# A change to a kernel

A Trainium2 kernel in raw Bass. Each change is traced through the code before it is run; then its result is given, and at the end why.

## The inputs

From the reference program:

~~~python
D_MODEL = 1024
BATCH = 1
SEQ = 512
DEPTH = 1
DEC_BATCH = 8
DEC_SEQ = 1
PAST_LEN = 1024
PAGE_SIZE = 128
LRU_WIDTH = D_MODEL
LRU_BLOCKS = 16
LRU_BLOCK = LRU_WIDTH // LRU_BLOCKS
CONV_W = 4
LRU_C = 8.0
N_HEADS = 16
N_KV = 4
GROUP = N_HEADS // N_KV
HEAD_DIM = 64
WINDOW = 128
NEG_INF = -1e30
N_GROUPS = 4
EXPERTS_PER_GROUP = 8
N_EXPERTS = N_GROUPS * EXPERTS_PER_GROUP
TOP_K = 2
EXPERT_FF = D_MODEL // 2
MOE_BLOCK = 128
ALPHA = (2 * DEPTH) ** 0.25
BETA = (8 * DEPTH) ** -0.25
LN_EPS = 1e-5
SPLITS = (LRU_WIDTH, LRU_WIDTH, N_HEADS * HEAD_DIM, N_KV * HEAD_DIM, N_KV * HEAD_DIM, D_MODEL, D_MODEL)
IN_WIDTH = sum(SPLITS)
kernel_name = "hawk_swa_sink_hiermoe_deepnorm_step"
~~~

The reference program's inputs, by name, type and shape:

~~~text
x_prompt: float32 [1, 512, 1024]
x_sample: float32 [8, 1, 1024]
cache_k: float32 [8, 128, 4, 64]
cache_v: float32 [8, 128, 4, 64]
state_conv: float32 [8, 3, 1024]
state_lru_h: float32 [8, 1024]
w_in: float32 [1024, 5632]
b_in: float32 [5632]
w_conv: float32 [4, 1024]
b_conv: float32 [1024]
w_rg: float32 [16, 64, 64]
b_rg: float32 [16, 64]
w_ig: float32 [16, 64, 64]
b_ig: float32 [16, 64]
lru_lambda: float32 [1024]
sinks: float32 [16]
w_lru_out: float32 [1024, 1024]
w_attn_out: float32 [1024, 1024]
w_o: float32 [1024, 1024]
ln1_g: float32 [1024]
ln1_b: float32 [1024]
w_group: float32 [1024, 4]
b_group: float32 [4]
w_router: float32 [1024, 32]
b_router: float32 [32]
w_gate: float32 [32, 1024, 512]
w_up: float32 [32, 1024, 512]
w_down: float32 [32, 512, 1024]
ln2_g: float32 [1024]
ln2_b: float32 [1024]
~~~

## The kernel

This version passes the check below. Parts that the changes do not touch are left out, as marked.

~~~python
from contextlib import ExitStack
import concourse.bass as bass
from concourse import mybir
F32 = mybir.dt.float32
F32R = mybir.dt.float32r
BF16 = mybir.dt.bfloat16
U32 = mybir.dt.uint32
I32 = mybir.dt.int32
ALU = mybir.AluOpType
ACT = mybir.ActivationFunctionType
AX = mybir.AxisListType
P = 128
D = 1024
KT = D // P
# ... lines 15 to 18 left out
TT = 5
ROWS = [P, P, P, P, NS]
CONV = 4
NQ, NKV, GRP, HD, WIN = 16, 4, 4, 64, 128
NB = SEQ // WIN
NG, EPG = 4, 8
NE = NG * EPG
NL = NG + NE
ALPHA = 2.0 ** 0.25
EPS = 1e-5
BIG = 1e30
CAP = 64
NOV = 16
NBLK = NE + NOV
FARAWAY = 8192
# ... lines 34 to 42 stand in the diff
         + [("q", i) for i in range(8)] + [("ly", i) for i in range(8)]
         + [("gl", i) for i in range(4)] + [("lo", i) for i in range(4)]
         + [("gl", i) for i in range(4, 8)] + [("lo", i) for i in range(4, 8)]
         + [("ga", i) for i in range(4)] + [("ao", i) for i in range(4)]
         + [("ga", i) for i in range(4, 8)] + [("ao", i) for i in range(4, 8)]
         + [("wo", i) for i in range(8)])
NT = len(TILES)
FIRST = {kind: min(t for t in range(NT) if TILES[t][0] == kind) for kind in dict(TILES)}
W_IN_COL = {"lx": 0, "ly": D, "q": 2 * D, "k": 3 * D, "v": 3 * D + 256, "gl": 3 * D + 512, "ga": 4 * D + 512}
BROW = {"lx": 0, "ly": 8, "q": 16, "k": 24, "v": 26, "gl": 28, "ga": 36}
R_WCONV, R_BCONV, R_BRG, R_BIG, R_LAM, R_G1, R_B1, NVEC = 44, 76, 84, 92, 100, 108, 116, 124
# ... lines 54 to 95 left out
def build(nc, A, O):
    ctx = ExitStack()
    with ctx:
        base = 16512
        def at(name, shape, dt, off):
            return nc.alloc_sbuf_tensor_at(name, shape, dt, offset=base + off)
        def sem(name):
            return ctx.enter_context(nc.semaphore(name))
# ... lines 104 to 106 left out
        oE, oF, oG, oH, oI, oJ = 126720, 139840, 148224, 172800, 189184, 205568
# ... lines 108 to 118 left out
        xrow = [at(f"xrow{n}", [P, D], F32, oC + 4096 * n) for n in range(TT)]
        vec = at("vec", [NVEC, P], F32, oC + 4096 * 5)
        st = at("st", [32, D], F32, oC + 4096 * 6)
# ... lines 122 to 133 left out
        oc = at("oc", [XPW - SEQ, D], F32, oF)
        qz = at("qz", [P, 16, 32], F32, oF)
        oh = at("oh", [NS + 1, D], F32, oF + 4096)
        sg = at("sg", [P, 4, T], F32, oF)
        raw = [at(f"raw{n}", [P, KT, 256], F32, oG + 8192 * n) for n in range(3)]
        rawL = [at(f"rawL{n}", [P, KT, 256], F32R, oG + 8192 * n) for n in range(3)]
        wh = [at(f"wh{n}", [P, KT, P], F32R, oH + 4096 * n) for n in range(AHEAD + 1)]
# ... lines 141 to 168 left out
        zn = [at(f"zn{n}", [P, D], F32, oG + 4096 * n) for n in range(TT)]
# ... lines 170 to 176 left out
        g8 = at("g8", [P, 2, 4], F32, oK + 2752)
        b8 = at("b8", [P, 2, 4], F32, oK + 2784)
# ... lines 179 to 181 left out
        ro = [oH]
# ... lines 183 to 207 left out
        hot = rt("hot", [P, 2, TT, NE])
        hotB = rt("hotB", [P, TT, NE], BF16)
        cum = rt("cum", [P, 4, NE])
        ov16 = rt("ov16", [P, NOV, NE])
        bkE = rt("bkE", [P, 2 * TT, NBLK])
        assert ro[0] <= oI
        tabG = at("tabG", [P, NBLK], U32, oK + 3040)
        tabD = at("tabD", [P, NBLK], U32, oK + 3232)
        tabW = at("tabW", [P, NBLK], F32, oK + 3424)
        ovT = at("ovT", [P, NOV + 1], I32, oK + 3616)
        ovf = at("ovf", [P, NOV + 1], F32, oK + 3712)
# ... lines 219 to 232 stand in the diff
        y_out = [at(f"yout{n}", [P, D], F32, 3 * SLOT + 12288 + 4096 * n) for n in range(2)]
        xr2 = [at(f"xr2{n}", [P, D], F32, 6 * SLOT + 4096 * n) for n in range(TT)]
        ln2G = at("ln2G", [P, D], F32, oI)
        ln2B = at("ln2B", [P, D], F32, oI + 4096)
        lnG = at("lnG", [P, D], F32, oI + 8192)
        lnB = at("lnB", [P, D], F32, oI + 12288)
        pair = [ctx.enter_context(nc.psum_tensor(f"ps{n}", [P, 2, 512], F32)) for n in range(4)]
        flat = [p[:, :, :].rearrange("p a b -> p (a b)") for p in pair]
        bank = [pair[n // 2][:, n % 2, :] for n in range(8)]
        x1_half = nc.dram_tensor("x1_half", [2 * T, 512], F32, kind="Internal").ap()
        ff_half = nc.dram_tensor("ff_half", [4 * T, 512], F32, kind="Internal").ap()
        x1_rows = x1_half.rearrange("(t h) n -> t (h n)", h=2)
        ff_rows = ff_half.rearrange("(k t h) n -> k t (h n)", k=2, h=2)
        s_vec, s_st, s_wg, s_snk, s_snr = sem("vec_loaded"), sem("state_loaded"), sem("gate_w_loaded"), sem("sinks_loaded"), sem("row_sinks_loaded")
        s_x = [sem(f"token_tile_loaded{n}") for n in range(TT)]
# ... lines 248 to 281 left out
        s_mg = sem("merged")
        s_ln = sem("ln1_loaded")
        s_zx = sem("residual_placed")
        s_wrg = sem("router_sums")
        s_zt, s_zc, s_lg = sem("z_T"), sem("z_copied"), sem("logits")
        s_mix, s_z, s_sd = sem("sum_ready"), sem("ln_stats"), sem("ln_root")
        s_x1 = sem("x1_ready")
        s_x1o = sem("x1_stored")
        s_rd, s_re = sem("route_differences"), sem("route_exps")
        s_hot, s_pre, s_oh10, s_tab, s_tabc, s_tabo = sem("one_hots"), sem("ranks"), sem("slot_one_hots"), sem("tables"), sem("tables_kept"), sem("overflow_table")
# ... lines 292 to 299 stand in the diff
        s_yp, s_ye = sem("block_out"), sem("block_out_scaled")
        s_ov = {n: sem("ov_" + n) for n in ("w", "ix", "g", "xt", "xe", "gu", "ge", "gt", "sg", "h1", "h", "y", "ye", "sc", "free")}
        s_l2 = sem("ln2_loaded")
        s_xr, s_xw = sem("x1_again"), sem("x1_whole")
        s_nr, s_nz, s_y2, s_y3 = sem("ln_factors"), sem("ln2_normal"), sem("ln2_scaled"), sem("y_ready")
        s_yo = [sem(f"y_stored{n}") for n in range(2)]
        d_c, p_c = sem("dve_order"), sem("pool_order")
        block = ctx.enter_context(nc.Block())
        def dmas(hc):
            return {"q": 4, "ao": 4}.get(TILES[2 * hc][0], 1)
        def raw_full(t):
            hc = t // 2
            return s_raw[hc % 3], 16 * sum(dmas(n) for n in range(hc % 3, hc + 1, 3))
        def emptied(t):
            who = LAST[TILES[t][0]]
            n = sum(LAST[TILES[m][0]] == who for m in range(t + 1))
            return (s_eva if who == "act" else s_evd), n
        def wcol(t, buf):
            return buf[(t // 2) % 3][:, :, (t % 2) * P:(t % 2 + 1) * P]
        def whi(t):
            return wh[t % (AHEAD + 1)][:, :, :]
        def halves(ap):
            return ap.rearrange("p (a b) -> p a b", a=2)
        def sample_cols(ap):
            return ap[:, XS:XCW:CONV]
        NUNIT = len(_UNITS)
# ... lines 326 to 333 stand in the diff
            w_in = A["w_in"].rearrange("(k p) n -> p k n", p=P)
            w_q = A["w_in"][:, 2 * D:3 * D].rearrange("(k p) (P a m) -> p k P a m", p=P, P=2, a=2)
            w_lo = A["w_lru_out"].rearrange("(k p) n -> p k n", p=P)
            w_ao = A["w_attn_out"].rearrange("(P a h c) n -> P a c h n", P=2, a=2, h=4)
            w_o = A["w_o"].rearrange("(k p) n -> p k n", p=P)
            def half_chunk(hc):
                kind, i = TILES[2 * hc]
                dst, s = raw[hc % 3], s_raw[hc % 3]
                if hc >= 3:
                    sp.wait_ge(s_proj, 2 * (hc - 3) + 2)
                if kind == "q":
                    p2, m = i // 4, (i % 4) // 2
                    for a in range(2):
                        for h in range(2):
                            sp.dma_start(dst[:, :, h * P + a * HD:h * P + (a + 1) * HD],
                                         w_q[:, :, p2, a, m * P + h * HD:m * P + (h + 1) * HD]).then_inc(s, 16)
                elif kind == "ao":
                    for p2 in range(2):
                        for a in range(2):
                            sp.dma_start(dst[a * HD:(a + 1) * HD, 4 * p2:4 * p2 + 4, :],
                                         w_ao[p2, a, :, :, i * P:i * P + 256]).then_inc(s, 16)
                else:
                    w = {"lo": w_lo, "wo": w_o}.get(kind, w_in)
                    c = W_IN_COL.get(kind, 0) + i * P
                    sp.dma_start(dst[:, :, :], w[:, :, c:c + 256]).then_inc(s, 16)
# ... lines 359 to 364 left out
            bq = A["b_in"][2 * D:3 * D].rearrange("(P a h c) -> P a h c", P=2, a=2, h=4)
# ... lines 366 to 372 left out
            sp.dma_start(vec[R_BIG:R_LAM, :], A["b_ig"].rearrange("(k a) c -> k (a c)", a=2)).then_inc(s_vec, 16)
            sp.dma_start(vec[R_LAM:R_G1, :], A["lru_lambda"].rearrange("(k c) -> k c", c=P)).then_inc(s_vec, 16)
            sp.dma_start(vec[R_G1:R_B1, :], A["ln1_g"].rearrange("(k c) -> k c", c=P)).then_inc(s_vec, 16)
            sp.dma_start(vec[R_B1:NVEC, :], A["ln1_b"].rearrange("(k c) -> k c", c=P)).then_inc(s_vec, 16)
            sp.dma_start(st[0:24, :], A["state_conv"].rearrange("b j d -> (b j) d")).then_inc(s_st, 16)
            sp.dma_start(st[24:32, :], A["state_lru_h"]).then_inc(s_st, 16)
            half_chunk(1)
            sp.wait_ge(s_cst, 2)
            for dst, src in ((wrg, A["w_rg"]), (wig, A["w_ig"])):
                blocks = src.rearrange("(k a) i j -> a i k j", a=2)
# ... lines 383 to 391 stand in the diff
                        sp.dma_start(dst[:, 4 * n:4 * n + 4, :].rearrange("p j f -> p (j f)"), src).then_inc(signal, 16)
                else:
                    src = A["w_down"][bass.ds(e, 1), :, :].rearrange("e (p j) d -> p (e j d)", p=P)
                    sp.dma_start(dst[:, :, :].rearrange("p a b -> p (a b)"), src).then_inc(signal, 16)
# ... lines 396 to 402 stand in the diff
                    sp.dma_start(rb[:, 0:NG], A["b_group"].rearrange("(a n) -> a n", a=1).to_broadcast([P, NG])).then_inc(s_ln, 16)
                    sp.dma_start(rb[:, NG:], A["b_router"].rearrange("(a n) -> a n", a=1).to_broadcast([P, NE])).then_inc(s_ln, 16)
                    sp.dma_start(g8[:, :, :], A["ln1_g"].rearrange("(h p q) -> p h q", h=2, q=4)).then_inc(s_ln, 16)
# ... lines 406 to 442 stand in the diff
                sp.dma_start(xr2[n][0:ROWS[n], :], rows(x1_rows, n)).then_inc(s_xr, 16)
            sp.wait_ge(s_tabo, 1)
            n_over = sp.value_load(ovT[0:1, NOV:NOV + 1], min_val=0, max_val=NOV)
            with sp.If(n_over > 0):
                with sp.Fori(0, NOV) as i:
# ... lines 448 to 457 stand in the diff
            for m, n in enumerate(ORDER):
                if m < TT - 1:
                    sp.wait_ge(s_y3, m + 1)
                else:
                    sp.wait_ge(s_y2, TT)
                dst = O["y_prompt"][0, n * P:(n + 1) * P, :] if n < 4 else O["y_sample"][:, 0, :]
                sp.dma_start(dst, y_out[m % 2][0:ROWS[n], :]).then_inc(s_yo[m % 2], 16)
            sp.wait_ge(s_yo[0], 48)
            sp.wait_ge(s_yo[1], 32)
            sp.wait_ge(s_kv_out, 64)
# ... lines 468 to 471 left out
        def _(pool):
            gp = nc.gpsimd
# ... lines 474 to 480 left out
            gp.memset(wrg[:, :, :], 0.0).then_inc(s_cst, 1)
            gp.memset(wig[:, :, :], 0.0).then_inc(s_cst, 1)
            link(gp.memset(ident[:, :], 0.0))
            gp.affine_select(out=ident[:, :], in_=ident[:, :], compare_op=ALU.not_equal, fill=1.0, base=0,
                             pattern=[[-1, P]], channel_multiplier=1).then_inc(s_cst, 1)
            gp.memset(xp[:, :, 0:3], 0.0).then_inc(s_cst, 1)
            link(gp.memset(epsT[:, 0:1], EPS))
            gp.memset(epsT[:, 1:2], 4.0 * EPS).then_inc(s_cst, 1)
            link(gp.memset(mask[:, :], 0.0))
            link(gp.affine_select(out=mask[:, :], in_=mask[:, :], compare_op=ALU.is_gt, fill=-BIG * 8, base=0,
                                  pattern=[[1, 256]], channel_multiplier=-1))
            gp.affine_select(out=mask[:, :], in_=mask[:, :], compare_op=ALU.is_ge, fill=-BIG * 8, base=WIN,
                             pattern=[[-1, 256]], channel_multiplier=1).then_inc(s_cst, 1)
            link(gp.memset(sks[:, :], 0.0))
# ... lines 495 to 519 left out
            gp.memset(qz[:, :, :], 0.0).then_inc(s_qz, 1)
# ... lines 521 to 524 left out
            for i in range(8):
                if i == 3:
                    pool.wait_ge(s_mg, 8)
                gp.tensor_tensor(zT[:, i, :], xTh[:, i, :].bitcast(F32), xTl[:, i, :].bitcast(F32), ALU.add).then_inc(s_zx, 1)
            pool.wait_ge(s_proj, NT)
            gp.iota(io4[:, :], [[1, NG]], base=0, channel_multiplier=0, allow_small_or_imprecise_dtypes=True).then_inc(s_rcst, 1)
            gp.iota(io32[:, :], [[1, NE]], base=0, channel_multiplier=0, allow_small_or_imprecise_dtypes=True).then_inc(s_rcst, 1)
            gp.iota(io128[:, :].rearrange("p (a b) -> p a b", a=2), [[0, 2], [1, CAP]], base=0, channel_multiplier=0,
                    allow_small_or_imprecise_dtypes=True).then_inc(s_rcst, 1)
            gp.iota(io48[:, :], [[1, NBLK]], base=0, channel_multiplier=0, allow_small_or_imprecise_dtypes=True).then_inc(s_rcst, 1)
            gp.iota(tokv[:, :, 0:1], [[0, 2], [0, 1]], base=2 * (T - P) - FARAWAY, channel_multiplier=2,
                    allow_small_or_imprecise_dtypes=True).then_inc(s_rcst, 1)
            gp.iota(tokv[:, :, 1:TT], [[0, 2], [2 * P, TT - 1]], base=-FARAWAY, channel_multiplier=2,
                    allow_small_or_imprecise_dtypes=True).then_inc(s_rcst, 1)
            link(gp.memset(tri[:, :], 1.0))
            link(gp.affine_select(out=tri[:, :], in_=tri[:, :], compare_op=ALU.is_gt, fill=0.0, base=0,
                                  pattern=[[1, P]], channel_multiplier=-1))
            gp.tensor_copy(triB[:, :], tri[:, :]).then_inc(s_rcst, 1)
            gp.memset(oneB[:, :], 1.0).then_inc(s_rcst, 1)
            link(gp.memset(valid[:, :], 1.0))
            gp.affine_select(out=valid[:, 0:1], in_=valid[:, 0:1], compare_op=ALU.is_ge, fill=0.0, base=NS - P,
                             pattern=[[0, 1]], channel_multiplier=1).then_inc(s_rcst, 1)
            pool.wait_ge(s_rcst, 9)
            gp.memset(off[0:CAP, :], float(FARAWAY)).then_inc(s_rcst, 1)
            pool.wait_ge(s_rcst, 10)
            gp.memset(off[CAP:P, :], float(FARAWAY + 1)).then_inc(s_rcst, 1)
            for m, n in enumerate(ORDER):
                pool.wait_ge(s_x1, m + 1)
# ... lines 553 to 559 stand in the diff
                pool.indirect_dma_start(out=dst[:, :], out_offset=None, in_=x1_half,
                                        in_offset=bass.IndirectOffsetOnAxis(ap=index[:, 0:1], axis=0),
                                        bounds_check=2 * T - 1, oob_is_err=False).then_inc(signal, 16)
            def store(src, index, signal):
# ... lines 564 to 603 stand in the diff
                    gp.tensor_copy(idG[0][:, :], tabG[:, bass.ds(i + NE, 1)]).then_inc(s_ov["ix"], 1)
                    gp.tensor_copy(idD[0][:, :], tabD[:, bass.ds(i + NE, 1)]).then_inc(s_ov["ix"], 1)
                    pool.wait_ge(s_ov["ix"], i * 2 + 2)
                    turn()
                    fetch(xg[0], idG[0], s_ov["g"])
                    pool.wait_ge(s_ov["ye"], i + 1)
                    turn()
                    store(ys[0], idD[0], s_ov["sc"])
                    pool.wait_ge(s_ov["sc"], i * 16 + 16)
                    pool.sem_inc(s_ov["free"], 1)
            for m, n in enumerate(ORDER[:-1]):
# ... lines 615 to 621 left out
                gp.tensor_tensor(y_out[m % 2][0:r, :], z2[m % 3][0:r, :], ln2B[0:r, :], ALU.add).then_inc(s_y3, 1)
        @block.tensor
        def _(pe):
# ... lines 625 to 696 left out
            def scores(u, hh):
# ... lines 698 to 711 left out
                for h2 in range(2):
                    for par in range(2):
                        half = slice(par * HD, (par + 1) * HD)
                        last = mm(pair[2][:, par, h2 * 256 + lo:h2 * 256 + 256], qT[half, 4 * p2 + 2 * hh + h2, n * P:(n + 1) * P],
                                  kT[half, p2, (n - 1) * P + lo:(n + 1) * P], start=True, stop=True)
# ... lines 717 to 849 left out
            for n in range(TT):
                mm(bank[7][:, n * NE:(n + 1) * NE], triB[:, :], hotB[:, n, :], start=True, stop=(n == 0))
                for m in range(n):
                    mm(bank[7][:, n * NE:(n + 1) * NE], oneB[:, :], hotB[:, m, :], start=False, stop=(m == n - 1))
            for m in range(TT):
                last = mm(bank[7][:, TT * NE:(TT + 1) * NE], oneB[:, :], hotB[:, m, :], start=(m == 0), stop=(m == TT - 1))
            last.then_inc(s_pre, 1)
            for m in range(2 * TT):
                if m % TT == 0:
                    pe.wait_ge(s_oh10, m // TT + 1)
# ... lines 860 to 882 stand in the diff
                    start, stop = half == 0 and q == 0, half == 1 and q == 3
# ... lines 884 to 929 stand in the diff
                with pe.Fori(0, NOV) as i:
                    pe.wait_ge(s_ov["free"], i + 1)
                    pe.wait_ge(s_ov["g"], i * 16 + 16)
                    transpose_x(xg[0], s_ov["xt"])
                    pe.wait_ge(s_ov["xe"], i * 2 + 2)
                    pe.wait_ge(s_ov["w"], i * 80 + 80)
                    product_gu(bank[1], xt[0], slot[0], 0)
                    product_gu(bank[1], xt[0], slot[1], 1).then_inc(s_ov["gu"], 1)
                    pe.wait_ge(s_ov["ge"], i + 1)
                    transpose_gu(gu[0], s_ov["gt"])
                    pe.wait_ge(s_ov["h"], i + 1)
                    product_down(bank[5], hT[0], slot[2], s_ov["y"])
            for m, n in enumerate(ORDER):
# ... lines 943 to 946 left out
                if m == 2:
                    pe.wait_ge(s_ye, NE)
# ... lines 949 to 955 left out
        def _(act):
            sc = nc.scalar
            for n in range(TT):
                r = ROWS[n]
                act.wait_ge(s_xT, n + 1)
                sc.activation(xTh[:, :, n * P:n * P + r], flat[n % 2].rearrange("p (k c) -> p k c", k=KT)[:, :, 0:r],
                              ACT.Copy).then_inc(s_xh, 1)
            def w_hi(t):
# ... lines 964 to 966 left out
                sc.activation(whi(t), wcol(t, raw), ACT.Copy).then_inc(s_hi, 1)
            def read_tile(t):
# ... lines 969 to 992 left out
                elif kind == "ly":
# ... lines 994 to 998 left out
                    sc.activation(y2[:, :], y2[:, :], ACT.Tanh, scale=0.7978845608028654).then_inc(s_yt, 1)
                elif kind in ("gl", "ga"):
# ... lines 1001 to 1010 left out
                    sc.activation(halves(sg[:, i % 4, :]), both, ACT.Tanh, bias=b2, scale=0.5).then_inc(s_eva, 1)
            def gate(i):
# ... lines 1013 to 1017 left out
                sc.activation(aL[:, i, :].rearrange("p (a b) -> p a b", a=2), pair[2][:, :, 0:XCW // 2], ACT.Sigmoid,
                              bias=col[:, R_BRG + i:R_BRG + i + 1]).then_inc(s_sig, 1)
                sc.activation(si[i % 2][:, :].rearrange("p (a b) -> p a b", a=2), pair[3][:, :, 0:XCW // 2], ACT.Sigmoid,
                              bias=col[:, R_BIG + i:R_BIG + i + 1]).then_inc(s_sig, 1)
                act.wait_ge(s_sig, 3 * i + 1)
                sc.activation(hL[:, i, :], aL[:, i, :], ACT.Tanh, scale=ncf[:, i:i + 1]).then_inc(s_sig, 1)
            def decay(first):
                for i in range(first, first + 4):
                    act.wait_ge(s_sig, 3 * (i + 1))
                    sc.activation(aL[:, i, :], aL[:, i, :], ACT.Exp, scale=cf[:, i:i + 1]).then_inc(s_a, 1)
# ... lines 1028 to 1031 left out
            def kv():
                act.wait_ge(s_kvT, 1)
                sc.activation(vtok[:, :, :].rearrange("p n c -> p (n c)"), flat[3], ACT.Copy).then_inc(s_kva, 1)
# ... lines 1035 to 1043 left out
            def probs_t(u, hh):
# ... lines 1045 to 1051 left out
                if n:
                    sc.activation(pT[:, :, 0, two], bank[6].rearrange("p (a q) -> p a q", a=2), ACT.Copy).then_inc(s_pa, 1)
                else:
                    sc.activation(pT[:, 0, 1, two], bank[6][:, 0:256], ACT.Copy).then_inc(s_pa, 1)
            def attend(u):
                p2, n = _UNITS[u]
                act.wait_ge(s_pv, u + 1)
                sc.activation(attH[:, 4 * p2:4 * p2 + 4, n * P:(n + 1) * P], bank[6].rearrange("p (h q) -> p h q", h=4),
                              ACT.Copy).then_inc(s_atth, 1)
            def cache_t(r):
                act.wait_ge(s_skT, r + 1)
                sc.activation(kS[:, 0, 4 * r:4 * r + 4, :], bank[6].rearrange("p (b w) -> p b w", b=4), ACT.Copy).then_inc(s_ska, 1)
# ... lines 1064 to 1069 left out
            def sample_att():
                act.wait_ge(s_spv, 1)
                o = bank[6][:, 0:P].rearrange("p (b P a h) -> p P a h b", b=NS, P=2, a=2)
                for a in range(2):
                    half = slice(a * HD, (a + 1) * HD)
                    for p2 in range(2):
                        ins = sc.activation(attH[half, 4 * p2:4 * p2 + 4, SEQ:T], o[half, p2, a, :, :], ACT.Copy)
# ... lines 1077 to 1080 left out
            sc.activation(lam[:, 1, :], lam[:, 0, :], ACT.Exp, scale=-1.0).then_inc(s_lamE, 1)
# ... lines 1082 to 1108 left out
                    sample_att()
            for m in range(TT):
                act.wait_ge(s_zt, m + 1)
                sc.activation(zn[m][:, :], flat[ZPAIR[m]], ACT.Copy).then_inc(s_zc, 1)
            act.wait_ge(s_cst, 5)
            act.wait_ge(s_z, TT)
            sc.activation(mv[:, :, 2:3], mv[:, :, 1:2], ACT.Sqrt, bias=epsT[:, 1:2]).then_inc(s_sd, 1)
            act.wait_ge(s_nr, 1)
            for m in range(TT):
                sc.activation(zn[m][:, :], zn[m][:, :], ACT.Identity, scale=mv[:, m, 3:4], bias=nb[:, m:m + 1]).then_inc(s_x1, 1)
            act.wait_ge(s_rd, 1)
# ... lines 1120 to 1157 stand in the diff
                with act.Fori(0, NOV) as i:
                    act.wait_ge(s_ov["free"], i + 1)
                    act.wait_ge(s_ov["gu"], i + 1)
                    sc.activation(gu[0][:, :], bank[1], ACT.Copy).then_inc(s_ov["ge"], 1)
                    act.wait_ge(s_ov["gt"], i + 1)
                    sc.activation(sgm[0][:, :, :], bank[4].rearrange("p (q s) -> p q s", q=4)[:, :, 0:CAP], ACT.Sigmoid).then_inc(s_ov["sg"], 1)
                    act.wait_ge(s_ov["y"], i + 1)
                    sc.activation(ys[0][:, :], bank[5], ACT.Copy, scale=tabW[:, bass.ds(i + NE, 1)]).then_inc(s_ov["ye"], 1)
            def normalise(m):
                r = ROWS[ORDER[m]]
                act.wait_ge(s_nr, m + 2)
                sc.activation(z2[m % 3][0:r, :], z2[m % 3][0:r, :], ACT.Identity, scale=mv[0:r, m % 3, 3:4],
# ... lines 1170 to 1179 left out
        def _(dve):
# ... lines 1181 to 1251 left out
            def square(first):
                for i in range(first, first + 4):
# ... lines 1254 to 1260 left out
            def scan(first):
                for i in range(first, first + 4):
# ... lines 1263 to 1280 left out
            def masked(u, hh):
# ... lines 1282 to 1291 left out
                for j in range(GRP):
                    head = (2 * p2 + j // 2) * GRP + 2 * hh + j % 2
                    v.tensor_tensor_reduce(out=sS[hh][:, j, lo:256], in0=pair[2][:, j // 2, (j % 2) * 256 + lo:(j % 2) * 256 + 256],
                                           in1=mask[:, lo:256], scale=HD ** -0.5, scalar=sk8[:, head:head + 1],
# ... lines 1296 to 1329 left out
            def cache_t(r):
                dve.wait_ge(s_skT, r + 1)
                v.tensor_copy(kS[:, 1, 4 * r:4 * r + 4, :], bank[7].rearrange("p (b w) -> p b w", b=4)).then_inc(s_skd, 1)
                if r == 1:
# ... lines 1334 to 1340 left out
                    for p2 in range(2):
                        for a in range(2):
                            half = slice(a * HD, (a + 1) * HD)
                            v.tensor_copy(q4[half, p2, 0, a, :, :], qT[half, 4 * p2:4 * p2 + 4, SEQ:T]).then_inc(s_qz, 1)
# ... lines 1345 to 1367 left out
            def sample_att():
                dve.wait_ge(s_sah, 2)
                o = bank[6][:, 0:P].rearrange("p (b P a h) -> p P a h b", b=NS, P=2, a=2)
                for a in range(2):
                    half = slice(a * HD, (a + 1) * HD)
                    for p2 in range(2):
                        ins = v.tensor_tensor(attL[half, 4 * p2:4 * p2 + 4, SEQ:T], o[half, p2, a, :, :],
                                              attH[half, 4 * p2:4 * p2 + 4, SEQ:T].bitcast(F32), ALU.subtract)
# ... lines 1376 to 1474 left out
            def norm_stats(z, r, k):
                v.bn_stats(st6[0:r, k % 2, 0, :], z[0:r, 0:512]).then_inc(d_c, 1)
                dc[0] += 1
                link(v.bn_stats(st6[0:r, k % 2, 1, :], z[0:r, 512:D]))
# ... lines 1479 to 1541 left out
            def floor64(x):
                link(v.tensor_scalar(x, x, 1.0 / CAP, 0.5 / CAP - 0.5, ALU.mult, ALU.add))
# ... lines 1544 to 1564 left out
            link(v.scalar_tensor_tensor(out=f[RANK], in0=f[INNER], scalar=-float(CAP), in1=f[RANK], op0=ALU.mult, op1=ALU.add))
# ... lines 1566 to 1584 left out
            link(v.tensor_tensor(ov16[:, :, :], inc, i16, ALU.is_le))
            link(v.tensor_reduce(ovf[:, 0:NOV], ov16[:, :, :], AX.X, ALU.add))
            link(v.tensor_scalar(ovf[:, 0:NOV], ovf[:, 0:NOV], float(NE - 1), None, ALU.min))
            link(v.tensor_copy(ovf[:, NOV:NOV + 1], cum[:, 2, NE - 1:NE]))
            v.tensor_copy(ovT[:, :], ovf[:, :]).then_inc(s_tabo, 1)
            dve.wait_ge(s_tab, 1)
            v.tensor_scalar(tabG[:, :], bank[6][:, 0:NBLK], off[:, 0:1], None, ALU.add).then_inc(s_tabc, 1)
            v.tensor_scalar(tabD[:, :], bank[6][:, NBLK:2 * NBLK], off[:, 0:1], None, ALU.add).then_inc(s_tabc, 1)
            v.tensor_copy(tabW[:, :], bank[6][:, 2 * NBLK:3 * NBLK]).then_inc(s_tabc, 1)
            def by_slot(ap):
# ... lines 1595 to 1629 stand in the diff
                r = ROWS[n]
                link(v.tensor_tensor(xr2[n][0:r, :], xr2[n][0:r, :], lnG[0:r, :], ALU.mult))
                v.tensor_tensor(xr2[n][0:r, :], xr2[n][0:r, :], lnB[0:r, :], ALU.add).then_inc(s_xw, 1)
            dve.wait_ge(s_tabo, 1)
            n_over = dve.value_load(ovT[0:1, NOV:NOV + 1], min_val=0, max_val=NOV)
            with dve.If(n_over > 0):
                with dve.Fori(0, NOV) as i:
                    dve.wait_ge(s_ov["xt"], i + 1)
                    v.tensor_tensor(by_slot(xt[0][:, :]), by_slot(bank[0]), per_slot(g8), ALU.mult).then_inc(s_ov["xe"], 1)
                    dve.wait_ge(s_ov["xe"], i * 2 + 1)
                    v.tensor_tensor(by_slot(xt[0][:, :]), by_slot(xt[0][:, :]), per_slot(b8), ALU.add).then_inc(s_ov["xe"], 1)
                    dve.wait_ge(s_ov["sg"], i + 1)
                    v.tensor_tensor(sgm[0][:, :, :], sgm[0][:, :, :], t4[:, :, 0:CAP], ALU.mult).then_inc(s_ov["h1"], 1)
                    dve.wait_ge(s_ov["h1"], i + 1)
                    v.tensor_tensor(hT[0][:, :, :], sgm[0][:, :, :], t4[:, :, CAP:P], ALU.mult).then_inc(s_ov["h"], 1)
            def stats2(m):
# ... lines 1646 to 1657 left out
                link(v.scalar_tensor_tensor(out=z[0:r, :], in0=xr2[n][0:r, :], scalar=ALPHA, in1=rows_sum,
# ... lines 1659 to 1692 left out
_OUTS = [("y_prompt", (1, SEQ, D)), ("y_sample", (NS, 1, D)),
         ("k_win_prompt", (1, WIN, NKV, HD)), ("v_win_prompt", (1, WIN, NKV, HD)),
         ("conv_prompt", (1, CONV - 1, D)), ("h_prompt", (1, D)),
         ("k_win_sample", (NS, WIN, NKV, HD)), ("v_win_sample", (NS, WIN, NKV, HD)),
         ("conv_sample", (NS, CONV - 1, D)), ("h_sample", (NS, D))]
# ... lines 1698 to 1708 left out
~~~

## The check

Each version is built for the chip and then run in the instruction-level simulator with its race detector on. The run must end, and the outputs must be finite and agree with the reference within bounds. A version can fail by a data race, a semaphore race, a deadlock, NaN or inf, wrong values, a read of memory that it has not written, or a refusal by the build. The simulator fills memory that was never written with NaN and refuses most reads of bytes that still belong to an earlier tile. The race detector takes semaphore waits and drains, with what follows from them, as order. Queue order serves between TensorE's matmuls and transposes, except in the row-tile case below; on another engine it does not order a compute instruction's write after an earlier compute instruction's read, whatever the distance. It also counts as data races, when nothing orders them, two engines on one PSUM bank and 32-partition quadrant, reads included; two matmuls from different row tiles of one tiling mode into one bank and quadrant; and two Pool instructions in which different Q7 cores both read or both write the same 16 partitions, the cores being counted from each operand's start partition. A wait on an engine's compute instruction covers its earlier compute instructions. Most reads of SBUF or PSUM bytes last written under another tensor's name are refused, padding included.

## Change 1, to the kernel above

~~~diff
--- before.py
+++ after.py
@@ -34,9 +34,8 @@
 XPW = 3 + SEQ + NS * CONV
 XCW = XPW - 3
 XS = SEQ + 3
-BODY = 6
-E_LOOP, E_TAIL = 4, 28
-RING = 9
+NXG = 4
+RING = 10
 SLOT = 16384
 AHEAD = 3
 TILES = ([("lx", i) for i in range(8)] + [("k", i) for i in range(2)] + [("v", i) for i in range(2)]
@@ -219,14 +218,15 @@
         rk = at("rk", [P, 2 * TT, P], F32, oI)
         bk = at("bk", [P, 2 * TT, 3, NBLK], F32, oI + 5120)
         slot = [at(f"slot{n}", [P, 8, 512], F32, SLOT * n) for n in range(RING)]
-        xg = [at(f"xg{n}", [P, 512], F32, oG + 2048 * n) for n in range(BODY)]
-        xt = [at(f"xt{n}", [P, 512], F32, oG + 12288 + 2048 * n) for n in range(3)]
-        gu = [at(f"gu{n}", [P, 512], F32, oG + 18432 + 2048 * n) for n in range(3)]
-        ys = [at(f"ys{n}", [P, 512], F32, oH + 8192 + 2048 * n) for n in range(3)]
-        sgm = [at(f"sgm{n}", [P, 4, CAP], F32, oH + 1024 * n) for n in range(3)]
-        hT = [at(f"hT{n}", [P, 4, CAP], F32, oH + 3072 + 1024 * n) for n in range(3)]
-        idG = [at(f"idG{n}", [P, 1], U32, oH + 6144 + 32 * n) for n in range(BODY)]
-        idD = [at(f"idD{n}", [P, 1], U32, oH + 6336 + 32 * n) for n in range(3)]
+        oX = RING * SLOT
+        xg = [at(f"xg{n}", [P, 512], F32, oX + 2048 * n) for n in range(NXG)]
+        xt = [at(f"xt{n}", [P, 512], F32, oX + 8192 + 2048 * n) for n in range(2)]
+        gu = [at(f"gu{n}", [P, 512], F32, oX + 12288 + 2048 * n) for n in range(2)]
+        ys = [at(f"ys{n}", [P, 512], F32, oX + 16384 + 2048 * n) for n in range(2)]
+        sgm = [at(f"sgm{n}", [P, 4, CAP], F32, oX + 20480 + 1024 * n) for n in range(2)]
+        hT = [at(f"hT{n}", [P, 4, CAP], F32, oX + 22528 + 1024 * n) for n in range(2)]
+        idG = [at(f"idG{n}", [P, 1], U32, oX + 24576 + 32 * n) for n in range(NXG)]
+        idD = [at(f"idD{n}", [P, 1], U32, oX + 24704 + 32 * n) for n in range(2)]
         f0 = [at(f"f0{n}", [P, D], F32, 4096 * n) for n in range(TT)]
         f1 = [at(f"f1{n}", [P, D], F32, 4096 * (TT + n)) for n in range(TT)]
         z2 = [at(f"z2{n}", [P, D], F32, 3 * SLOT + 4096 * n) for n in range(3)]
@@ -292,8 +292,8 @@
         s_rcst, s_turn = sem("router_constants"), sem("pool_turn")
         s_wx = [sem(f"chunk_loaded{n}") for n in range(RING)]
         s_ig, s_id = sem("gather_index"), sem("scatter_index")
-        s_g = [sem(f"gathered{n}") for n in range(BODY)]
-        s_sct = [sem(f"scattered{n}") for n in range(3)]
+        s_g = [sem(f"gathered{n}") for n in range(NXG)]
+        s_sct = [sem(f"scattered{n}") for n in range(2)]
         s_xtp, s_xte = sem("block_T"), sem("block_T_scaled")
         s_guh, s_gup, s_gue = sem("gate_up_half"), sem("gate_up"), sem("gate_up_copied")
         s_gt, s_sgm, s_h1, s_hh = sem("gate_up_T"), sem("gate_sigmoid"), sem("gate_silu"), sem("hidden")
@@ -326,8 +326,12 @@
         def cols(m):
             return slice(T - P, T) if m == 0 else slice((m - 1) * P, m * P)
         ZPAIR = [2, 0, 1, 2, 0]
-        def uses(i, c, r):
-            return i * (BODY // r) + c // r + 1
+        def landed(n):
+            return s_wx[n % RING], sum(32 if m % 3 < 2 else 16 for m in range(n % RING, n + 1, RING))
+        def read_by(n):
+            return (s_guh, s_gup, s_yp)[n % 3], n // 3 + 1
+        def stored(e):
+            return s_sct[e % 2], 16 * (e // 2 + 1)
         @block.sync
         def _(sp):
             sp.dma_start(xrow[0][:, :], A["x_prompt"][0, 0:P, :]).then_inc(s_x[0], 16)
@@ -383,9 +387,11 @@
                 for a in range(2):
                     sp.dma_start(dst[a * HD:(a + 1) * HD, :, a * HD:(a + 1) * HD], blocks[a, :, :, :]).then_inc(s_wg, 16)
             sp.dma_start(sk8[:, :], A["sinks"].rearrange("(a n) -> a n", a=1).to_broadcast([P, NQ])).then_inc(s_snk, 16)
-            def chunk(c, e, j, dst=None, signal=None):
-                dst = slot[3 * j + c] if dst is None else dst
-                signal = s_wx[3 * j + c] if signal is None else signal
+            def load(n):
+                if n >= RING:
+                    sp.wait_ge(*read_by(n - RING))
+                chunk(n % 3, n // 3, slot[n % RING], s_wx[n % RING])
+            def chunk(c, e, dst, signal):
                 if c < 2:
                     for n, w in enumerate(("w_gate", "w_up")):
                         src = A[w][bass.ds(e, 1), c * (D // 2):(c + 1) * (D // 2), :].rearrange("e (p j) f -> p (e j f)", p=P)
@@ -396,7 +402,7 @@
             for hc in range(2, NT // 2):
                 half_chunk(hc)
                 if hc == 24:
-                    chunk(2, 1, 1)
+                    load(5)
                     sp.wait_ge(s_rec, 8)
                     sp.dma_start(wr[:, :, 0:NG], A["w_group"].rearrange("(k p) n -> p k n", p=P)).then_inc(s_ln, 16)
                     sp.dma_start(wr[:, :, NG:], A["w_router"].rearrange("(k p) n -> p k n", p=P)).then_inc(s_ln, 16)
@@ -406,37 +412,27 @@
                     sp.dma_start(b8[:, :, :], A["ln1_b"].rearrange("(h p q) -> p h q", h=2, q=4)).then_inc(s_ln, 16)
                 if hc == 32:
                     sp.wait_ge(s_zx, 8)
-                    chunk(0, 0, 0)
-                    chunk(1, 0, 0)
+                    load(0)
+                    load(1)
                     sp.wait_ge(s_mg, 8)
-                    chunk(2, 0, 0)
-            chunk(0, 1, 1)
-            chunk(1, 1, 1)
+                    load(2)
+            load(3)
+            load(4)
             def rows(ap, n):
                 return ap[n * P:n * P + ROWS[n], :]
             sp.wait_ge(s_proj, NT)
-            chunk(0, 2, 2)
-            chunk(1, 2, 2)
+            load(6)
+            load(7)
             sp.wait_ge(s_zt, TT)
             sp.wait_ge(s_lg, 1)
-            chunk(2, 2, 2)
-            def next_chunks(i, c):
-                e = i * BODY + c
-                sp.wait_ge(s_guh, e - 2)
-                chunk(0, e, c % 3)
-                sp.wait_ge(s_gup, e - 2)
-                chunk(1, e, c % 3)
-                sp.wait_ge(s_yp, e - 2)
-                chunk(2, e, c % 3)
-            for c in range(3, E_LOOP):
-                next_chunks(0, c)
-            with sp.Fori(0, (E_TAIL - E_LOOP) // BODY) as i:
-                for c in range(E_LOOP, E_LOOP + BODY):
-                    next_chunks(i, c)
-            for c in range(E_TAIL, NE):
-                next_chunks(0, c)
+            load(8)
+            sp.wait_ge(s_x1o, 16 * TT)
+            load(9)
+            sp.wait_ge(s_tab, 1)
             for dst, src in ((lnG, A["ln1_g"]), (lnB, A["ln1_b"]), (ln2G, A["ln2_g"]), (ln2B, A["ln2_b"])):
                 sp.dma_start(dst[:, :], src.rearrange("(a n) -> a n", a=1).to_broadcast([P, D])).then_inc(s_l2, 16)
+            for n in range(RING, 3 * NE):
+                load(n)
             sp.wait_ge(s_gup, NE - 2)
             sp.wait_ge(s_x1o, 16 * TT)
             for n in ORDER:
@@ -448,10 +444,10 @@
                     ex = sp.value_load(ovT[0:1, bass.ds(i, 1)], min_val=0, max_val=NE - 1)
                     sp.wait_ge(s_ov["free"], i + 1)
                     for c in range(3):
-                        chunk(c, ex, 0, slot[c], s_ov["w"])
+                        chunk(c, ex, slot[c], s_ov["w"])
                 sp.wait_ge(s_ov["free"], NOV + 1)
-            for j in range(3):
-                sp.wait_ge(s_sct[j], 16 * len(range(j, NE, 3)))
+            for e in (NE - 2, NE - 1):
+                sp.wait_ge(*stored(e))
             for n in ORDER:
                 sp.dma_start(f0[n][0:ROWS[n], :], rows(ff_rows[0], n)).then_inc(s_x[n], 16)
                 sp.dma_start(f1[n][0:ROWS[n], :], rows(ff_rows[1], n)).then_inc(s_x[n], 16)
@@ -553,7 +549,7 @@
                 pool.dma_start(x1_rows[n * P:n * P + ROWS[n], :], zn[m][P - ROWS[n]:P, :]).then_inc(s_x1o, 16)
             pool.wait_ge(s_rcst, 11)
             pool.wait_ge(s_x1o, 16 * TT)
-            for j in range(BODY):
+            for j in range(NXG):
                 link(gp.memset(xg[j][:, :], 0.0))
             pool.wait_ge(s_tabc, 3)
             def fetch(dst, index, signal):
@@ -564,40 +560,36 @@
                 pool.indirect_dma_start(out=ff_half, out_offset=bass.IndirectOffsetOnAxis(ap=index[:, 0:1], axis=0),
                                         in_=src[:, :], in_offset=None,
                                         bounds_check=4 * T - 1, oob_is_err=False).then_inc(signal, 16)
-            def gather(i, c, first=False):
-                e, j = i * BODY + c, c % BODY
-                if not first:
-                    pool.wait_ge(s_xtp, e - 5)
-                gp.tensor_copy(idG[j][:, :], tabG[:, bass.ds(e, 1)]).then_inc(s_ig, 1)
+            def gather(e):
+                j = e % NXG
+                if e >= NXG:
+                    pool.wait_ge(s_xtp, e - NXG + 1)
+                gp.tensor_copy(idG[j][:, :], tabG[:, e:e + 1]).then_inc(s_ig, 1)
                 pool.wait_ge(s_ig, e + 1)
                 turn()
                 fetch(xg[j], idG[j], s_g[j])
-            def scatter(i, c):
-                e, j = i * BODY + c, c % 3
-                if c >= 3:
-                    pool.wait_ge(s_sct[j], uses(i, c - 3, 3) * 16)
-                gp.tensor_copy(idD[j][:, :], tabD[:, bass.ds(e, 1)]).then_inc(s_id, 1)
+            def scatter(e):
+                j = e % 2
+                if e >= 2:
+                    pool.wait_ge(*stored(e - 2))
+                gp.tensor_copy(idD[j][:, :], tabD[:, e:e + 1]).then_inc(s_id, 1)
                 pool.wait_ge(s_id, e + 1)
                 pool.wait_ge(s_ye, e + 1)
                 turn()
                 store(ys[j], idD[j], s_sct[j])
-            for e in range(4):
-                gather(0, e, True)
-            for e in range(E_LOOP):
-                gather(0, e + 4, e < 2)
+            for e in range(NXG):
+                gather(e)
+            for e in range(NE):
+                if e + NXG < NE:
+                    gather(e + NXG)
                 if e:
-                    scatter(0, e - 1)
-            with pool.Fori(0, (E_TAIL - E_LOOP) // BODY) as i:
-                for c in range(E_LOOP, E_LOOP + BODY):
-                    gather(i, c + 4)
-                    scatter(i, c - 1)
-            for e in range(E_TAIL, NE + 1):
-                scatter(0, e - 1)
+                    scatter(e - 1)
+            scatter(NE - 1)
             pool.wait_ge(s_tabo, 1)
             n_over = pool.value_load(ovT[0:1, NOV:NOV + 1], min_val=0, max_val=NOV)
             with pool.If(n_over > 0):
-                for j in range(3):
-                    pool.wait_ge(s_sct[j], 16 * len(range(j, NE, 3)))
+                for e in (NE - 2, NE - 1):
+                    pool.wait_ge(*stored(e))
                 pool.sem_inc(s_ov["free"], 1)
                 with pool.Fori(0, NOV) as i:
                     pool.wait_ge(s_ov["free"], i + 1)
@@ -860,23 +852,22 @@
                 last = mm(bank[6][:, 0:3 * NBLK], rk[:, m, :], bk[:, m, :, :].rearrange("p a b -> p (a b)"),
                           start=(m == 0), stop=(m == 2 * TT - 1))
             last.then_inc(s_tab, 1)
-            def block_t(i, c):
-                pe.wait_ge(s_g[c % BODY], uses(i, c, BODY) * 16)
-                if c:
-                    pe.wait_ge(s_xte, 2 * (i * BODY + c))
-                transpose_x(xg[c % BODY], s_xtp)
+            def block_t(e):
+                pe.wait_ge(s_g[e % NXG], 16 * (e // NXG + 1))
+                if e:
+                    pe.wait_ge(s_xte, 2 * e)
+                transpose_x(xg[e % NXG], s_xtp)
             def transpose_x(src, signal):
                 for q in range(4):
                     last = nc.tensor.transpose(bank[0][:, q * P:(q + 1) * P], src[:, q:512:4], ident[:, :])
                 last.then_inc(signal, 1)
-            def gate_up(i, c):
-                e, j = i * BODY + c, c % 3
+            def gate_up(e):
                 pe.wait_ge(s_xte, 2 * e + 2)
-                if c >= 3:
+                if e >= 3:
                     pe.wait_ge(s_gue, e - 2)
                 for half, signal in enumerate((s_guh, s_gup)):
-                    pe.wait_ge(s_wx[3 * j + half], uses(i, c, 3) * 32)
-                    product_gu(bank[1 + j], xt[j], slot[3 * j + half], half).then_inc(signal, 1)
+                    pe.wait_ge(*landed(3 * e + half))
+                    product_gu(bank[1 + e % 3], xt[e % 2], slot[(3 * e + half) % RING], half).then_inc(signal, 1)
             def product_gu(out, x, w, half):
                 for q in range(4):
                     tokens = x[:, q * P + half * CAP:q * P + (half + 1) * CAP]
@@ -884,46 +875,39 @@
                     mm(out[0:CAP, :], tokens, w[:, q, :], start=start, stop=stop)
                     last = mm(out[CAP:P, :], tokens, w[:, 4 + q, :], start=start, stop=stop)
                 return last
-            def gate_up_t(i, c):
-                e = i * BODY + c
+            def gate_up_t(e):
                 pe.wait_ge(s_gue, e + 1)
-                if c:
+                if e:
                     pe.wait_ge(s_hh, e)
-                transpose_gu(gu[c % 3], s_gt)
+                transpose_gu(gu[e % 2], s_gt)
             def transpose_gu(src, signal):
                 for q in range(4):
                     last = nc.tensor.transpose(bank[4][:, q * P:(q + 1) * P], src[:, q:512:4], ident[:, :])
                 last.then_inc(signal, 1)
-            def down(i, c):
-                e, j = i * BODY + c, c % 3
+            def down(e):
                 pe.wait_ge(s_hh, e + 1)
-                pe.wait_ge(s_wx[3 * j + 2], uses(i, c, 3) * 16)
-                if c >= 3:
+                pe.wait_ge(*landed(3 * e + 2))
+                if e >= 3:
                     pe.wait_ge(s_ye, e - 2)
-                product_down(bank[5 + j], hT[j], slot[3 * j + 2], s_yp)
+                product_down(bank[5 + e % 3], hT[e % 2], slot[(3 * e + 2) % RING], s_yp)
             def product_down(out, h, w_down, signal):
                 for q in range(4):
                     for a in range(2):
                         last = mm(out[a * CAP:(a + 1) * CAP, :], h[:, q, :], w_down[:, 2 * q + a, :],
                                   start=(q == 0), stop=(q == 3))
                 last.then_inc(signal, 1)
-            def expert(i, c):
-                gate_up(i, c)
-                if not (isinstance(i, int) and c + 1 == NE):
-                    block_t(i, c + 1)
-                if c:
-                    down(i, c - 1)
-                gate_up_t(i, c)
+            def expert(e):
+                gate_up(e)
+                if e + 1 < NE:
+                    block_t(e + 1)
+                if e:
+                    down(e - 1)
+                gate_up_t(e)
             pe.wait_ge(s_tabc, 3)
-            block_t(0, 0)
-            for e in range(E_LOOP):
-                expert(0, e)
-            with pe.Fori(0, (E_TAIL - E_LOOP) // BODY) as i:
-                for c in range(E_LOOP, E_LOOP + BODY):
-                    expert(i, c)
-            for e in range(E_TAIL, NE):
-                expert(0, e)
-            down(0, NE - 1)
+            block_t(0)
+            for e in range(NE):
+                expert(e)
+            down(NE - 1)
             pe.wait_ge(s_tabo, 1)
             n_over = pe.value_load(ovT[0:1, NOV:NOV + 1], min_val=0, max_val=NOV)
             with pe.If(n_over > 0):
@@ -1120,38 +1104,30 @@
             sc.activation(g20[G_EXP][:, :, :], g20[G_EXP][:, :, :], ACT.Exp).then_inc(s_re, 1)
             act.wait_ge(s_rd, 2)
             sc.activation(w5[DIFF][:, :], w5[DIFF][:, :], ACT.Exp).then_inc(s_re, 1)
-            def copy_gu(i, c):
-                e, j = i * BODY + c, c % 3
+            def copy_gu(e):
                 act.wait_ge(s_gup, e + 1)
-                if c >= 3:
-                    act.wait_ge(s_gt, e - 2)
-                sc.activation(gu[j][:, :], bank[1 + j], ACT.Copy).then_inc(s_gue, 1)
-            def scale_out(i, c):
-                e, j = i * BODY + c, c % 3
+                if e >= 2:
+                    act.wait_ge(s_gt, e - 1)
+                sc.activation(gu[e % 2][:, :], bank[1 + e % 3], ACT.Copy).then_inc(s_gue, 1)
+            def scale_out(e):
                 act.wait_ge(s_yp, e + 1)
-                if c >= 3:
-                    act.wait_ge(s_sct[j], uses(i, c - 3, 3) * 16)
-                sc.activation(ys[j][:, :], bank[5 + j], ACT.Copy, scale=tabW[:, bass.ds(e, 1)]).then_inc(s_ye, 1)
-            def sigmoid(i, c):
-                e, j = i * BODY + c, c % 3
+                if e >= 2:
+                    act.wait_ge(*stored(e - 2))
+                sc.activation(ys[e % 2][:, :], bank[5 + e % 3], ACT.Copy, scale=tabW[:, e:e + 1]).then_inc(s_ye, 1)
+            def sigmoid(e):
                 act.wait_ge(s_gt, e + 1)
-                if c >= 3:
-                    act.wait_ge(s_hh, e - 2)
-                sc.activation(sgm[j][:, :, :], bank[4].rearrange("p (q s) -> p q s", q=4)[:, :, 0:CAP], ACT.Sigmoid).then_inc(s_sgm, 1)
-            def expert(i, c):
-                copy_gu(i, c)
-                if c:
-                    scale_out(i, c - 1)
-                sigmoid(i, c)
+                if e >= 2:
+                    act.wait_ge(s_hh, e - 1)
+                sc.activation(sgm[e % 2][:, :, :], bank[4].rearrange("p (q s) -> p q s", q=4)[:, :, 0:CAP], ACT.Sigmoid).then_inc(s_sgm, 1)
+            def expert(e):
+                copy_gu(e)
+                if e:
+                    scale_out(e - 1)
+                sigmoid(e)
             act.wait_ge(s_tabc, 3)
-            for e in range(E_LOOP):
-                expert(0, e)
-            with act.Fori(0, (E_TAIL - E_LOOP) // BODY) as i:
-                for c in range(E_LOOP, E_LOOP + BODY):
-                    expert(i, c)
-            for e in range(E_TAIL, NE):
-                expert(0, e)
-            scale_out(0, NE - 1)
+            for e in range(NE):
+                expert(e)
+            scale_out(NE - 1)
             act.wait_ge(s_tabo, 1)
             n_over = act.value_load(ovT[0:1, NOV:NOV + 1], min_val=0, max_val=NOV)
             with act.If(n_over > 0):
@@ -1595,35 +1571,29 @@
                 return ap.rearrange("p (q h s) -> p q h s", q=4, h=2)
             def per_slot(ap):
                 return ap[:, :, :].rearrange("p h (q a) -> p q h a", a=1).to_broadcast([P, 4, 2, CAP])
-            def copy_xt(i, c):
-                e, j = i * BODY + c, c % 3
+            def copy_xt(e):
+                x = by_slot(xt[e % 2][:, :])
                 dve.wait_ge(s_xtp, e + 1)
-                if c >= 3:
-                    dve.wait_ge(s_gup, e - 2)
-                v.tensor_tensor(by_slot(xt[j][:, :]), by_slot(bank[0]), per_slot(g8), ALU.mult).then_inc(s_xte, 1)
+                if e >= 2:
+                    dve.wait_ge(s_gup, e - 1)
+                v.tensor_tensor(x, by_slot(bank[0]), per_slot(g8), ALU.mult).then_inc(s_xte, 1)
                 dve.wait_ge(s_xte, 2 * e + 1)
-                v.tensor_tensor(by_slot(xt[j][:, :]), by_slot(xt[j][:, :]), per_slot(b8), ALU.add).then_inc(s_xte, 1)
-            def hidden(i, c):
-                e, j = i * BODY + c, c % 3
+                v.tensor_tensor(x, x, per_slot(b8), ALU.add).then_inc(s_xte, 1)
+            def hidden(e):
                 dve.wait_ge(s_sgm, e + 1)
-                v.tensor_tensor(sgm[j][:, :, :], sgm[j][:, :, :], t4[:, :, 0:CAP], ALU.mult).then_inc(s_h1, 1)
+                v.tensor_tensor(sgm[e % 2][:, :, :], sgm[e % 2][:, :, :], t4[:, :, 0:CAP], ALU.mult).then_inc(s_h1, 1)
                 dve.wait_ge(s_h1, e + 1)
-                if c >= 3:
-                    dve.wait_ge(s_yp, e - 2)
-                v.tensor_tensor(hT[j][:, :, :], sgm[j][:, :, :], t4[:, :, CAP:P], ALU.mult).then_inc(s_hh, 1)
-            def expert(i, c):
-                if not (isinstance(i, int) and c + 1 == NE):
-                    copy_xt(i, c + 1)
-                hidden(i, c)
+                if e >= 2:
+                    dve.wait_ge(s_yp, e - 1)
+                v.tensor_tensor(hT[e % 2][:, :, :], sgm[e % 2][:, :, :], t4[:, :, CAP:P], ALU.mult).then_inc(s_hh, 1)
+            def expert(e):
+                if e + 1 < NE:
+                    copy_xt(e + 1)
+                hidden(e)
             t4 = bank[4].rearrange("p (q s) -> p q s", q=4)
-            copy_xt(0, 0)
-            for e in range(E_LOOP):
-                expert(0, e)
-            with dve.Fori(0, (E_TAIL - E_LOOP) // BODY) as i:
-                for c in range(E_LOOP, E_LOOP + BODY):
-                    expert(i, c)
-            for e in range(E_TAIL, NE):
-                expert(0, e)
+            copy_xt(0)
+            for e in range(NE):
+                expert(e)
             dve.wait_ge(s_xr, 16 * TT)
             dve.wait_ge(s_l2, 64)
             for m, n in enumerate(ORDER):
~~~

### Trace

1. Hunks in order.
- Constants: `BODY`, `E_LOOP`, `E_TAIL` go; `NXG = 4`; `RING` 9→10.
- Addresses: `slot` gets a tenth buffer; `xg`, `xt`, `gu`, `ys`, `sgm`, `hT`, `idG`, `idD` move to `oX = RING * SLOT`, with depth 4 or 2.
- Semaphores: `s_g` has 4, `s_sct` 2, `s_wx` 10.
- Helpers: `uses` goes; `landed`, `read_by`, `stored` come.
- SP: `load(n)` puts chunk n in `slot[n % 10]`; the `lnG`…`ln2B` loads move before the chunk stream, after `s_tab`; the final scatter waits change.
- Pool: `gather`/`scatter` unrolled.
- PE: `block_t`, `gate_up`, `gate_up_t`, `down` unrolled, slots by `(3e+c) % 10`.
- ACT and DVE: unrolled, two-deep buffers.

2. Addresses. `oX` = 163840. xg 163840–172032, xt 172032–176128, gu to 180224, ys to 184320, sgm to 186368, hT to 188416, idG to 188544, idD to 188608. This stays below `oI` = 189184, with 576 bytes to spare. Slot 9 is 147456–163840, so it meets xg exactly and does not overlap it.

3. Do the moved buffers land on live bytes? zn runs from oG = 148224 to 168704, so slot 9 and xg[0..2] cover parts of it. SP does `sp.wait_ge(s_x1o, 16 * TT)` before `load(9)`, and Pool waits for the same before the xg memsets. Five stores at 16 each make 80, the full total, so every zn read by DMA has finished. raw[2] lies under xg up to 172032; `pool.wait_ge(s_proj, NT)` precedes. sg, if T is 520, ends at 148160 and reaches slot 9 too; its merging is waited on earlier by `s_mg`. Some tensors in lines 170 to 181 are not shown, so nothing is claimed about them.

4. xt, gu, ys, sgm, hT now sit over router scratch from oH = 172800. Pool and ACT wait `s_tabc, 3` before their first writes. DVE's first xt write waits `s_xtp, 1`, and PE's `block_t(0)` follows `pe.wait_ge(s_tabc, 3)`. That increment covers all earlier DVE router work, so the order goes through a semaphore and not only through DVE's queue.

5. The moved norm loads write oI to oI+16384, over rk (5120 B) and bk (5760 B). PE reads those in the matmuls that end in `last.then_inc(s_tab, 1)`, and SP now has `sp.wait_ge(s_tab, 1)`. Those two readers are done. The place of `off`, which DVE reads after `s_tab`, is left out.

6. Two-deep buffers, first, middle, last. xt: `copy_xt(2)` waits `s_gup` 1, so gate_up(0) has read xt[0]; e = 17 waits 16; e = 31 waits 30. gu: `copy_gu(2)` waits `s_gt` 1, the transpose of expert 0. sgm: `sigmoid(2)` waits `s_hh` 1. hT: `hidden(2)` waits `s_yp` 1, down(0). ys: `scale_out(2)` waits `stored(0)` = (s_sct[0], 16). All match the last reader. PSUM stays three-deep with `s_gue` e−2 and `s_ye` e−2, bank 0 with `s_xte` 2e, bank 4 with `s_hh` e.

7. Gather and scatter. gather(4) waits `s_xtp` 1: block 0's transpose, which itself waited s_g[0] ≥ 16, so idG[0] and xg[0] are both free. gather(31) waits 28. scatter(2) waits 16 on s_sct[0] before rewriting idD[0]. scatter(31) waits `stored(29)` = 16·15 = 240. Each slot has its own semaphore with one DMA in flight.

8. Chunk counts. Slot 0 holds chunks 0, 10, 20: 32, then 32 (10%3 = 1), then 16 (20%3 = 2); `landed(20)` = 80. Reuse: `load(10)` waits `read_by(0)` = s_guh 1; `load(50)` waits `read_by(40)` = s_gup 14; `load(95)` waits `read_by(85)` = s_gup 29. Chunk 5 is loaded first into slot 5, but each slot has its own count. Out-of-order issue does no harm.

9. Deadlock? Load 3e needs down of expert e−4; load 3e+2 needs gate_up(e−3). PE reaches both before gate_up(e). Pool at trip e wants block_t(e), issued in PE's expert e−1, then `s_ye` e, from ACT's expert e. Expert e+1's gather was issued at trip e−3. The chain always steps back, with no cycle.

10. Tail reuse of slots. f0 and f1 are 0–40960, slots 0–2, last chunks 90, 91, 92, and SP waits both last scatters. z2 and y_out in slots 3 and 4 are written after those loads. xr2 is at 6·16384 = 98304, up to 118784: slot 6 (xr2[0..3]) and the first part of slot 7 (xr2[4]). What guards that load? `sp.wait_ge(s_gup, NE - 2)`, 30, and `s_x1o`, both unchanged.

11. Who last reads slots 6 and 7 now? Before, slot 3j+c held expert e%3 = j: slots 6 and 7 held gate/up chunks, the last of expert 29, whose read gives s_gup = 30. Now slot 7 ends with chunk 87 = expert 29 half 0, covered by 30. Slot 6 ends with chunk 86 (86%10 = 6), 86 = 3·28+2: expert 28's `w_down`, read by `down(28)` from `slot[(3 * 28 + 2) % RING]`. Its completion is s_yp = 29.

12. Is down(28) before s_gup = 30 on PE? `expert(29)` runs `gate_up(29)`, which makes s_gup 30, then `block_t(30)`, then `down(28)`. So it comes after. Do SP's earlier waits cover it? The last s_yp wait is `load(93)`: `read_by(83)` = s_yp 28, down(27). `load(94)` and `load(95)` wait s_guh 29 and s_gup 29. Nothing waits s_yp 29, and the lines between the wait and the xr2 DMA stand in the diff whole.

13. So the xr2[0..3] DMAs write 98304–114688 while eight matmuls of down(28) may still be reading those bytes.

14. Weighing. Early and middle trips close; operands stay on engines and memories they already used. The one fault is the stale `s_gup, NE - 2` guard, which fitted the nine-slot mapping. It is unordered on every schedule. The race detector should report it as SP's xr2 load against `down(28)`; damaged weights would only follow if timing allowed. Forecast: a data race in SBUF slot 6.

Verdict before the run: it fails with a data race (chance of passing: 4 in 100).

### Result

The version failed with a data race.

~~~text
RaceCondition: Single-core race (core 0)
READ(slot6_192) without proper synchronization with prior op WRITE(xr20_231) that updates x1_again to 32, but this READ only waited on x1_again >= 0. The prior op is SDMA packets on HWDGE queue of SP (qSPDynamicHW) engines 0,1,2,3,4,5,6,7,8,9,10,11,12,13,14,15 (#254 on engine 0).
Prior Instruction I-625 :  SP DMACopy out=[dt.float32@xr20_231_set:[[1024, 128], [1, 1024]]] in=[dt.float32@x1_half_set:[[1024, 128], [1, 1024]]] queue=qSPDynamicHW mode=Copy oob_is_err=True cce_op=AluOpType.bypass single_packet=False ant_dge_precooked=True  update:S[x1_again]+=16
Current Instruction I-6741 :  PE Matmult wait:S[block_out_scaled]>=26 out=[dt.float32@ps3_set:[[1024, 64], [1, 512]]] in=[dt.float32@slot6_192_set:[[4096, 128], [1, 512]], dt.float32@hT0_208_set:[[256, 128], [1, 64]]] start_tensor_calc=True stop_tensor_calc=False tile_size=(128, 64) tile_position=(0, 0) 
~~~

## Trying a fix

Steps 11 to 13 found this race. The matmul's wait on block_out_scaled >= 26 is `e - 2` for e = 28, reading slot6; x1_again 32 marks the xr20 load, unordered with it. The repair makes SP wait for `down(28)`, s_yp 29, before the xr2 loads.

~~~diff
--- before.py
+++ after.py
@@ -435,4 +435,5 @@
                 load(n)
             sp.wait_ge(s_gup, NE - 2)
+            sp.wait_ge(s_yp, NE - 3)
             sp.wait_ge(s_x1o, 16 * TT)
             for n in ORDER:
~~~

`NE - 3` is 29, the increment of `down(28)`, which itself waited for chunk 86 to land, so both its reads and that load precede the xr2 DMAs. Slot 7 stays covered by s_gup 30. No cycle arises: all chunk loads are issued before this wait, and PE needs nothing later from SP for `down(28)`. Slots 0 to 4 are reused behind the last scatters. The remaining risk is a fault over left-out tensors near slot 9 or `oI`, hidden so far. Chance of passing: 87 in 100.

The patched version passed the check.

The run confirms that the race is gone and that no other fault shows in the check; the patched version was not run on a chip. The patch cures the fault. It orders slightly more than is needed: `xr2[4]`, in slot 7, now waits for `down(28)` too, although `s_gup` = 30 was enough for it. Placing `xr2` at `7 * SLOT` would also do by the printed code, since slots 7 and 8 end with chunks 87 and 88.

## Why change 1 failed

An overwrite must be ordered after the last reader of its bytes; the rule comes from the code and the message. Before the change slots 6 and 7 last held expert 29's gate/up chunks, so `s_gup` = 30 was enough. A chip is exposed too: the DMA and PE are ordered only by semaphores, and x1 rows could replace weights (not run).

The trace in hindsight. Step 11 decided it, by recounting which chunk slot 6 holds last; step 12 then placed its reader after the unchanged guard. Both hold. The doubts of steps 3 and 5 about left-out lines (other tensors in 170 to 181, the place of `off`) drew no report in the patched version's check.

To carry over. When a ring's depth changes, recompute which chunk each slot holds last, and check that the first write of every tensor later laid over a slot is ordered after that chunk's last reader, and not only after the reader of the chunk that the old mapping put there.
